# A change to a kernel

A Trainium2 kernel in raw Bass. Each change is traced through the code before it is run; then its result is given, and at the end why.

## The inputs

From the reference program:

~~~python
D_MODEL = 1024
BATCH = 1
SEQ = 256
DEPTH = 1
HG_HEADS = 8
HG_KEY_DIM = 128
HG_VAL_DIM = D_MODEL // HG_HEADS
HG_KEY = HG_HEADS * HG_KEY_DIM
HG_VAL = HG_HEADS * HG_VAL_DIM
HG_CHUNK = 64
SG_GROUPS = 8
SG_GROUP_DIM = 64
SG_WIDTH = SG_GROUPS * SG_GROUP_DIM
SG_CHUNK = 128
FFN_HIDDEN = ((8 * D_MODEL // 3 + 255) // 256) * 256
PLE_DIM = 256
EPS = 1e-6
IN_SPLITS = (HG_KEY, HG_KEY, HG_KEY, HG_VAL, HG_VAL, SG_WIDTH, SG_WIDTH, D_MODEL, D_MODEL)
N_IN = HG_KEY * 3 + HG_VAL * 2 + SG_WIDTH * 2 + D_MODEL * 2
DEPTH_2 = 2
N_MIXERS = 2
FOURIER_GROUPS = 4
FOURIER_GROUP_DIM = D_MODEL // FOURIER_GROUPS
RET_HEADS = 4
RET_QK_DIM = D_MODEL // RET_HEADS
RET_V_DIM = 2 * RET_QK_DIM
RET_CHUNK = 128
ROPE_BASE = 10000.0
D_FF = -(-8 * D_MODEL // (3 * 256)) * 256
_drawn_inputs = setup_inputs
def setup_inputs(seed=0):
    out = dict(first_inputs(seed))
    for name, value in second_inputs(seed + 1).items():
        if name != "x":
            out[name + "_2"] = value
    return out
def setup_inputs(seed=0):
    import zlib
    import numpy as np
    out = dict(_drawn_inputs(seed))
    spreads = {}
    factors = {'sg_b': 2.684,
     'sg_ln_b': 5.742,
     'b_ada_2': 6.359,
     'norm_mix_g_2': 8.0,
     'norm_ffn_g_2': 8.0,
     'final_norm_g_2': 2.824,
     'b_ada_final_2': 4.281}
    for name, (base, spread) in spreads.items():
        noise = np.random.default_rng([zlib.crc32(name.encode()), seed]).standard_normal(out[name].shape)
        drawn = base * np.exp(spread * noise) if base else spread * noise
        out[name] = __import__('jax').numpy.asarray(drawn.astype(out[name].dtype))
    for name, factor in factors.items():
        out[name] = (out[name] * factor).astype(out[name].dtype)
    return out
~~~

## The kernel

This version passes the check below. Parts that the changes do not touch are left out, as marked.

~~~python
from contextlib import ExitStack
import concourse.bass as bass
from concourse import mybir
F32 = mybir.dt.float32
F32R = mybir.dt.float32r
U8 = mybir.dt.uint8
ALU = mybir.AluOpType
ACT = mybir.ActivationFunctionType
AX = mybir.AxisListType
P = 128
S = 256
TT = S // P
D = 1024
KT = D // P
# ... lines 15 to 17 left out
HEADS = 8
HH = HEADS // 2
RH = 4
RV = 512
# ... lines 22 to 28 stand in the diff
STAGES = [("zu", 2), ("zv", 2), ("qa", 2), ("fa", 2), ("ba", 2), ("zi", 4), ("zg", 4),
          ("qb", 2), ("fb", 2), ("bb", 2), ("ga", 4), ("gb", 4), ("wb", 2), ("wa", 4),
          ("wout", 4), ("ple", 1), ("ffn0", 2 * GROUPS), ("down0", GROUPS), ("pleg", 4),
          ("fo", 4), ("ffn1", 2 * GROUPS), ("down1", GROUPS), ("rva", 4), ("rq", 4), ("rk", 4), ("rvb", 4),
          ("rg", 8), ("ro", 8), ("ffn2", 2 * GROUPS), ("down2", GROUPS)]
W0 = {}
NW = 0
for _name, _n in STAGES:
    W0[_name] = NW
# ... lines 38 to 40 left out
BANKS = 4
# ... lines 42 to 63 left out
ORDER = stream_order()
# ... lines 65 to 72 left out
def plan_psum():
    use, u = {}, 0
    for name, n in [("zu", 1), ("zv", 1), ("qa", 1), ("fa", 1), ("ba", 1), ("zi", 2), ("zg", 2),
                    ("qb", 1), ("fb", 1), ("bb", 1), ("ga", 2), ("gb", 2), ("wb", 2), ("wa", 2),
                    ("wout", 2), ("ffn0", GROUPS), ("down0", 2), ("pleg", 2),
                    ("fo", 2), ("ffn1", GROUPS), ("down1", 2), ("rva", 2), ("rq", 2), ("rk", 2), ("rvb", 2),
                    ("rg", 4), ("ro", 2), ("ffn2", GROUPS), ("down2", 2)]:
# ... lines 80 to 86 stand in the diff
             ("h0", GROUPS, "split"), ("tx", 4, "split"),
             ("norm2", 2, "norm"), ("dft1", 4, "split"),
             ("norm2b", 2, "norm"), ("rows0", 2, "row_copied"), ("dft1b", 4, "split"),
             ("norm3", 4, "norm"), ("h1", GROUPS, "split"), ("rows1", 2, "row_copied"),
             ("norm4", 4, "norm"), ("sc", 4, "sc_read"), ("rows2", 2, "row_copied"),
             ("av", 8, "av_read"), ("ty", 8, "split"), ("norm5", 4, "norm"),
             ("h2", GROUPS, "split"), ("rows3", 2, "row_copied"), ("rows4", 2, "row_copied"), ("rows5", 2, "row_copied")]
    for name, n, kind in table:
        jobs[name] = k
        for _ in range(n):
# ... lines 97 to 100 left out
            sem = {"norm": ("norm_read", "norm_act")[half], "split": "lo_done"}.get(kind, kind)
# ... lines 102 to 108 left out
USE, JOB, RELEASE, SPLIT = plan_psum()
def tile_job(name, t, half=0):
    if name == "norm0":
        return JOB[name] + 2 * half + t
    return (JOB[name + "b"] if name in ("norm1", "norm2") and t else JOB[name] + 2 * t) + half
PIECES = 4
# ... lines 115 to 117 left out
RQ = {}
NRQ = 0
for _name, _n in [("norm0", 2), ("ln", 2), ("pva", 2), ("pvb", 2), ("mix", 4), ("ffn", 2),
                  ("norm2", 2), ("norm3", 2), ("norm4", 2), ("av", 8), ("norm5", 2), ("norm6", 2)]:
    RQ[_name] = NRQ
# ... lines 123 to 126 left out
def program(nc, stream, x, pT, cols, rows, sg_wT, masks, ident, dft, rot, decay, out):
    with ExitStack() as ctx:
        base = (nc.sbuf_base + 255) // 256 * 256
        def sb(name, kb, shape, dt=F32):
            return nc.alloc_sbuf_tensor_at(name, shape, dt, offset=int(base + kb * 1024))
        raw = sb("raw", 0, [P, RAW, 2048])
        w_hi = sb("w_hi", 24, [P, WS, 2048], F32R)
        w_lo = sb("w_lo", 56, [P, WS, 2048], F32R)
        ht = [sb("ht_hi", 96, [P, KT, S], F32R), sb("ht_lo", 104, [P, KT, S], F32R)]
        gt = [sb("gt_hi", 112, [P, FT, S], F32R), sb("gt_lo", 134, [P, FT, S], F32R)]
        xres = sb("xres", 156, [P, TT, D])
        xn = sb("xn", 164, [P, TT, D])
        idn = sb("idn", 172, [P, P])
        ones_r = sb("ones", 172.5, [P, P], F32R)
        ones = ones_r[:].bitcast(F32)
# ... lines 142 to 144 left out
        lbt = sb("lbt", 174.75, [P, 5, 16])
        expo = sb("expo", 175.125, [P, 4])
        st = sb("st", 175.25, [P, NRQ, 3, 4])
        bn = sb("bn", 177, [P, 2, 6])
# ... lines 149 to 154 stand in the diff
        zg = sb("zg", 185.25, [P, TT, D])
        hgrow = sb("hgrow", 201.25, [P, 2, 512])
        msk = sb("msk", 205.25, [P, 8, P], U8)
        sgw = sb("sgw", 185.25, [P, HEADS, P])
        vg = sb("vg", 189.25, [P, TT, 512])
        lnrow = sb("lnrow", 193.25, [P, 2, 512])
        qf = sb("qf", 112, [P, HH, S])
# ... lines 162 to 200 left out
        pair = [ctx.enter_context(nc.psum_tensor(f"pair{i}", [P, 2, 512], F32)) for i in range(2)]
        tp = [ctx.enter_context(nc.psum_tensor(f"tp{i}", [P, 512], F32)) for i in range(BANKS)]
        warm = tp[BANKS - 1]
        sems = {}
        def sem(name):
            if name not in sems:
                sems[name] = ctx.enter_context(nc.semaphore(name))
# ... lines 208 to 214 stand in the diff
        half_ready = sem("half_ready")
        evac = [sem("evac0"), sem("evac1")]
        tp_done = sem("tp_done")
        t_hi = sem("t_hi")
        lo_done = sem("lo_done")
        norm_read = sem("norm_read")
        norm_act = sem("norm_act")
        crow_in = sem("crow_in")
        ss_done = sem("ss_done")
        ms_done = sem("ms_done")
        rstd_done = sem("rstd_done")
        xn_done = sem("xn_done")
        x_ready = sem("x_ready")
        x_in = [sem("x_in0"), sem("x_in1")]
# ... lines 229 to 273 left out
        def colv(name, i, n=1):
            return col[:, COLS[name] + i:COLS[name] + i + n]
        def mixed(gr):
            return pair[(USE["fo"] + gr // 2) % 2][:, gr % 2, :]
        def at_least(eng, s, value):
            if value > 0:
                eng.wait_ge(s, value)
# ... lines 281 to 296 stand in the diff
            for n, (t, a, b) in enumerate([(0, 0, D)] + [(1, a, b) for a, b in LAST]):
                sp.wait_ge(out_ready, n + 1)
                sp.dma_start(out[t, :, a:b], outb[:, t, a:b]).then_inc(out_done, 16)
            sp.wait_ge(out_done, 64)
        @block.gpsimd
        def _(pool):
# ... lines 303 to 306 left out
            def rsqrt(q, n=1, w=1):
                for r in range(q, q + n):
                    pool.wait_ge(ms_done, r + 1)
                    g.tensor_tensor(st[:, r, 2, 0:w], st[:, r, 1, 0:w], expo[:, 0:w], ALU.pow).then_inc(rstd_done, 1)
# ... lines 311 to 313 left out
            pool.dma_start(lnrow[:, 0, :], rows[0:1, 0:512].to_broadcast([P, 512])).then_inc(sgu_in, 16)
            pool.dma_start(lnrow[:, 1, :], rows[0:1, 512:1024].to_broadcast([P, 512])).then_inc(sgu_in, 16)
            pool.wait_ge(hi_done, pieces_done(5))
            pool.dma_start(crow[:], rows[4:5, :].to_broadcast([P, D])).then_inc(crow_in, 16)
            pool.dma_start(hgrow[:].rearrange("p a b -> p (a b)"), rows[1:2, :].to_broadcast([P, D])).then_inc(hg_in, 16)
# ... lines 319 to 322 left out
            pool.wait_ge(tp_done, JOB["ta"] + 4)
            pool.dma_start(prow[:].rearrange("p a b -> p (a b)"),
                           rows[2:4, :].rearrange("(o a) b -> o (a b)", o=1).to_broadcast([P, 2 * D])).then_inc(prow_in, 16)
            for t in range(TT):
                pool.wait_ge(tp_done, JOB["tm"] + 2 * t + 2)
                pool.dma_start(xres[:, t, :], x[:, t, :]).then_inc(x_again[t], 16)
# ... lines 329 to 336 left out
            pool.wait_ge(tp_done, JOB["rows1"] + 2)
# ... lines 338 to 344 left out
        def _(pe):
            def passes(a, b):
                return [(a[1], b[0]), (a[0], b[0]), (a[0], b[1])]
            wsp = (w_hi, w_lo)
            def wait_chunk(w):
                pe.wait_ge(raw_done, pieces_done(AT_RAW["w", w]))
            def claim_pair(use):
                if use >= 2:
                    wait_evac(pe, use - 2)
            def claim(k):
# ... lines 355 to 361 stand in the diff
                                       b[:, w % WS, k * 512:(k + 1) * 512],
                                       start=(c == 0 and k == 0 and n == 0), stop=(c == 1 and k == 3 and n == 2))
                if t == TT - 1:
                    mm.then_inc(w_used, 1)
# ... lines 366 to 371 left out
            def wide(w, use):
                for c in range(2):
                    wide_chunk(w + c, use, c)
# ... lines 375 to 385 left out
            def turned_head(w, use, norm, split):
                for c in range(4):
                    wait_chunk(w + c)
                    if c < 2:
                        wait_split(split, c + 1)
                    if c % 2 == 0:
                        claim_pair(use + c // 2)
                    wide_part(w + c, use + c // 2, c % 2, 0)
                    if c == 2:
                        norm()
                for c in range(4):
                    if c < 2:
                        wait_split(split, 3 + c)
                    wide_part(w + c, use + c // 2, c % 2, 1)
# ... lines 400 to 422 left out
            def outer_by_pieces(w, n, use, src, before, after):
                def part(c, t, a0, b0, dst, first=0):
# ... lines 425 to 466 left out
            def turn(k, srcs):
                claim(k)
                for n, a in enumerate(srcs):
                    mm = pe.transpose(tp[k % BANKS][:, n * P:(n + 1) * P], a, idn[:])
                mm.then_inc(tp_done, 1)
            def turn_tile(name, src, t, ready, n):
                def go():
                    pe.wait_ge(ready, n)
                    for half in range(2):
                        turn(tile_job(name, t) + half,
                             [src[:, t, (4 * half + k) * P:(4 * half + k + 1) * P] for k in range(4)])
                return go
# ... lines 479 to 493 left out
            def ffn(name, jobs, norm, split):
                turned_head(W0[name], USE[name], norm, split)
                hidden(name, jobs, 0)
                for j in range(FIRST, GROUPS):
                    wide(W0[name] + 2 * j, USE[name] + j)
                    hidden(name, jobs, j - 1)
            def down(name, jobs, after, last=False):
# ... lines 501 to 503 left out
                after = {(0, 1): lambda: hidden(name.replace("down", "ffn"), jobs, GROUPS - 1), **after}
# ... lines 505 to 523 left out
            def levels(half, name):
                job = JOB["pa" if half == 0 else "pb"]
                for lv in range(8):
# ... lines 527 to 530 left out
                    for s in range(2):
# ... lines 532 to 536 left out
                        mm.then_inc(tp_done, 1)
            def across(half):
# ... lines 539 to 541 left out
                for s in range(2):
# ... lines 543 to 548 left out
                    mm.then_inc(tp_done, 1)
            def values(half):
                pe.wait_ge(sem("p_copied"), 16 * half + 16)
                pe.wait_ge(sem("off_copied"), 2 * half + 2)
                for t in range(TT):
                    k = JOB["pva" if half == 0 else "pvb"] + t
                    claim(k)
                    for hd in range(HH):
                        for s in range(2):
                            mm = pe.matmul(tp[k % BANKS][:, hd * P:(hd + 1) * P], at[:, s, hd, t * P:(t + 1) * P],
                                           vv[:, s, (HH * half + hd) * P:(HH * half + hd + 1) * P],
                                           start=(s == 0), stop=(s == 1))
                    mm.then_inc(tp_done, 1)
# ... lines 562 to 570 stand in the diff
                    piece = PIECES * c + k + 1
                    if t == 0:
                        pe.wait_ge(hi_done, piece)
                    if k == 0:
# ... lines 575 to 587 stand in the diff
                    mm.then_inc(w_used, 1)
            def keep_warm(n):
# ... lines 590 to 605 stand in the diff
                    if name == "ba" and c == 0:
                        pe.wait_ge(ln_done, 2)
                        pe.wait_ge(sgu_in, 48)
                        for t in range(TT):
                            k = JOB["sgu"] + t
# ... lines 611 to 614 left out
                            mm.then_inc(tp_done, 1)
# ... lines 616 to 630 left out
            outer(W0["wb"], 2, USE["wb"], lambda part, k, t: bt[part][:, t, k * P:(k + 1) * P],
                  after={(0, 0): lambda: across(1), (1, 0): lambda: values(1),
                         (0, 1): turn_tile("ta", zg, 0, a_out, 3)})
            outer(W0["wa"], 4, USE["wa"], tiles(gt),
                  before={(0, 0): lambda: wait_split("ta", 2), (0, 1): lambda: wait_split("ta", 4)},
                  after={(1, 0): turn_tile("ta", zg, 1, a_out, 4),
                         (0, 1): turn_tile("tm", ga, 0, merged, 1)})
# ... lines 638 to 651 stand in the diff
                    k = JOB[name] + gr
                    if gr % 2 == 0:
                        wait_split(normed, 1 + gr // 2)
                    claim(k)
                    for d in range(2):
                        for n, (a, b) in enumerate(passes(ht, cs)):
                            mm = pe.matmul(tp[k % BANKS][:, 0:2 * HALF].rearrange("p (a b) -> p a b", a=2),
# ... lines 659 to 661 left out
                    mm.then_inc(tp_done, 1)
            def tokens(name, t, groups):
                for gr in groups:
                    wait_split(name, gr + 1)
                    for m in range(2):
                        for part in range(2):
                            for o, (a, b) in enumerate(passes(tt, cs)):
                                mm = pe.matmul(mixed(gr)[:, m * S:(m + 1) * S],
                                               a[:, t, gr, part * HALF + m:part * HALF + m + P],
                                               b[:, t, (2 - m) * part * S:((2 - m) * part + 1) * S],
                                               start=(t == 0 and m == 0 and part == 0 and o == 0),
                                               stop=(t == 1 and m == 1 and part == 1 and o == 2))
                    if t:
                        mm.then_inc(mix_done, 1)
            features("dft1", 0, "norm2")
# ... lines 677 to 694 stand in the diff
            for c in range(4):
                wide_chunk(W0["rvb"] + c, USE["rvb"] + c // 2, c % 2)
                if c == 1:
                    pe.wait_ge(rot_done, 4)
                if c:
                    for hd in ((), (0,), (1, 2), (3,))[c]:
# ... lines 701 to 706 left out
                        mm.then_inc(tp_done, 1)
            gate_rows("rows2", 3, dgb)
            def turn_head(hd):
                pe.wait_ge(y_done, hd + 1)
                for t in range(TT):
                    turn(JOB["ty"] + 2 * hd + t, [gg[:, t, (4 * hd + k) * P:(4 * hd + k + 1) * P] for k in range(4)])
            for c in range(8):
                wide_chunk(W0["rg"] + c, USE["rg"] + c // 2, c % 2)
                if c == 0:
                    wait_evac(pe, USE["rvb"])
                    wait_evac(pe, USE["rvb"] + 1)
                    pe.wait_ge(ar_done, RH)
                if c < RH:
                    for t in range(TT):
                        k = JOB["av"] + 2 * c + t
                        claim(k)
                        for s in range(2):
                            for n, (a, b) in enumerate([(ar_lo, vr_hi[:, s, c * RV:(c + 1) * RV]),
                                                        (ar_hi, vr_hi[:, s, c * RV:(c + 1) * RV]), (ar_hi, vr_lo[c][:, s, :])]):
                                mm = pe.matmul(tp[k % BANKS][:], a[:, c, s, t * P:(t + 1) * P], b,
                                               start=(s == 0 and n == 0), stop=(s == 1 and n == 2))
                        mm.then_inc(tp_done, 1)
                elif c > RH:
                    turn_head(c - RH - 1)
# ... lines 731 to 738 stand in the diff
        def _(act):
            sc = nc.scalar
            act.dma_start(idn[:], ident).then_inc(idn_in, 16)
            act.dma_start(col[:], cols).then_inc(col_in, 16)
            def split_hi(w):
# ... lines 744 to 749 left out
                sc.activation(w_hi[:, w % WS, :], raw[:, n % RAW, :], ACT.Copy).then_inc(hi_done, 1)
# ... lines 751 to 754 left out
            def evacuate(dst, use, func, scale=1.0, last=True):
                ins = sc.activation(dst, pair[use % 2][:], func, scale=scale)
                if last:
                    ins.then_inc(evac[use % 2], 1)
            def hi(k, dst, src=None):
                if src is None:
                    at_least(act, tp_done, k + 1)
                    src = tp[k % BANKS][:]
                sc.activation(dst, src, ACT.Copy).then_inc(t_hi, 1)
            def norm_squares(q, t, n_x):
                act.wait_ge(x_ready, n_x) if n_x else act.wait_ge(x_in[t], 16)
                sc.activation(xn[:, t, :], xres[:, t, :], ACT.Square, accum_out=st[:, q, 0, 0:1]).then_inc(ss_done, 1)
            def norm_scaled(name, t, scale, shift, dst, half=1):
                k = tile_job(name, t, half)
                act.wait_ge(tp_done, k + 1)
                if k in SPLIT:
                    at_least(act, lo_done, SPLIT[k] - 1)
                for m in range(4):
                    f = 4 * half + m
                    ins = sc.activation(dst[:, m * P:(m + 1) * P], tp[k % BANKS][:, m * P:(m + 1) * P], ACT.Identity,
                                        scale=scale[:, f:f + 1], bias=0.0 if shift is None else shift[:, f:f + 1])
                ins.then_inc(sem(RELEASE[k][0]), 1)
            def norm_hi(name, t, half):
                k = tile_job(name, t, half)
                act.wait_ge(sem(RELEASE[k][0]), RELEASE[k][1])
                hi(k, ht[0][:, 4 * half:4 * half + 4, t * P:(t + 1) * P],
                   hb[:, k % 2, :].rearrange("p (k s) -> p k s", k=4))
# ... lines 782 to 785 left out
            def post_squares(q, t, w, use, halves):
# ... lines 787 to 790 left out
                sc.activation(xn[:, t, :].rearrange("p (a b) -> p a b", a=2), pair[(use + t) % 2][:], ACT.Square,
                              accum_out=st[:, q, 0, 0:1]).then_inc(ss_done, 1)
# ... lines 793 to 816 left out
            def across(half):
                for s in range(2):
# ... lines 819 to 822 left out
                    sc.activation(at[:, s, :, (1 - s) * P:(2 - s) * P], tp[k % BANKS][:].rearrange("p (a b) -> p a b", a=HH),
                                  ACT.Copy).then_inc(sem("off_copied"), 1)
            def value_squares(half):
                for t in range(TT):
                    k = JOB["pva" if half == 0 else "pvb"] + t
                    act.wait_ge(tp_done, k + 1)
                    if half:
                        act.wait_ge(a_out, 2)
                    sc.activation(osq[:, t, :], tp[k % BANKS][:], ACT.Square).then_inc(pv_sq, 1)
# ... lines 832 to 834 left out
            def ffn(name, jobs):
                w, use = W0[name], USE[name]
                for j in range(GROUPS):
                    pair_ready(w + 2 * j + 1)
                    if j >= 2:
                        act.wait_ge(tp_done, JOB[jobs] + j - 1)
                    sc.activation(prod[:, j % 2, :, :], pair[(use + j) % 2][:, :, 0:256], ACT.Silu).then_inc(silu_done, 1)
                    if j:
                        hidden_his(jobs, j - 1)
                    tick(w + 2 * j)
                    tick(w + 2 * j + 1)
            def _two(a, k):
                act.wait_ge(tp_done, k + 1)
                return a.rearrange("p (a b) -> p a b", a=2)
            def gate_rows(name, row):
                for half in range(2):
                    k = JOB[name] + half
# ... lines 852 to 887 stand in the diff
                tick(W0[q])
                if half:
                    act.wait_ge(tp_done, JOB["offa"] + 2)
# ... lines 891 to 893 left out
                sc.activation(qf[:], pair[USE[q] % 2][:].rearrange(as4, b=2), ACT.Silu).then_inc(evac[USE[q] % 2], 1)
                if half == 0:
                    act.wait_ge(crow_in, 16)
                    sc.activation(crow[:], crow[:], ACT.Silu).then_inc(ca_done, 1)
# ... lines 898 to 904 left out
                sc.activation(kf[:], pair[USE[f] % 2][:].rearrange(as4, b=2), ACT.Sigmoid, scale=-1.0).then_inc(evac[USE[f] % 2], 1)
# ... lines 906 to 912 left out
                sc.activation(kb[:], pair[USE[b] % 2][:].rearrange(as4, b=2), ACT.Sigmoid, scale=-1.0).then_inc(evac[USE[b] % 2], 1)
# ... lines 914 to 925 left out
            def gated_chunks(half, name0, plan):
                for lv in range(8):
                    w = W0[name0] + lv
                    if lv % 2 == 1:
                        pair_ready(w)
                        dst, func = plan[lv // 2]
# ... lines 932 to 967 left out
                norm_scaled("norm1", 0, colv("ffn_pre", 0, 8), None, hb[:, tile_job("norm1", 0, half) % 2, :], half)
# ... lines 969 to 1085 left out
            for n, (a, b) in enumerate(LAST):
                act.wait_ge(x_ready, 14 + n)
                sc.activation(xn[:, 1, a:b], xres[:, 1, a:b], ACT.Square,
                              accum_out=st[:, RQ["norm6"] + 1, 0, n:n + 1]).then_inc(ss_done, 1)
        @block.vector
        def _(dve):
# ... lines 1092 to 1097 left out
            def as_f32(a):
                return a.bitcast(F32)
            whi32 = as_f32(w_hi[:])
            ht32, gt32, tt32 = as_f32(ht[0][:]), as_f32(gt[0][:]), as_f32(tt[0][:])
# ... lines 1102 to 1108 left out
            def ada(a):
                n = AT_RAW["a", a]
                wait_landed(dve, n)
                for half in range(2):
                    src = raw[:, n % RAW, half * D:(half + 1) * D]
                    ins = v.scalar_tensor_tensor(out=src, in0=src, scalar=1.0, in1=crow[:], op0=ALU.mult, op1=ALU.mult,
                                                 accum_out=mod[:, 2 * a + half:2 * a + half + 1])
# ... lines 1116 to 1120 left out
            def ready(use, t, w, halves):
# ... lines 1122 to 1125 left out
            def mean(q):
                dve.wait_ge(ss_done, SS[q])
                v.tensor_scalar(st[:, q, 1, 0:1], st[:, q, 0, 0:1], 1.0 / D, EPS, ALU.mult, ALU.add).then_inc(ms_done, 1)
            def mean_square(q):
                mean(q)
                dve.wait_ge(rstd_done, q + 1)
            def two(a):
                return a.rearrange("p (a b) -> p a b", a=2)
            def norm(q, t, before=None):
# ... lines 1135 to 1138 left out
            def scaled(name, t, scale, shift, dst, half=0):
                k = tile_job(name, t, half)
                dve.wait_ge(tp_done, k + 1)
                if k in SPLIT:
                    at_least(dve, lo_done, SPLIT[k] - 1)
                for m in range(4):
                    f = 4 * half + m
                    ins = v.tensor_scalar(dst[:, m * P:(m + 1) * P], tp[k % BANKS][:, m * P:(m + 1) * P],
                                          scale[:, f:f + 1], None if shift is None else shift[:, f:f + 1],
                                          ALU.mult, *(() if shift is None else (ALU.add,)))
                ins.then_inc(sem(RELEASE[k][0]), 1)
            def norm_lo(name, t, half):
                k = tile_job(name, t, half)
                dve.wait_ge(t_hi, SPLIT[k] + 1)
                where = (slice(None), slice(4 * half, 4 * half + 4), slice(t * P, (t + 1) * P))
                v.tensor_tensor(ht[1][where], hb[:, k % 2, :].rearrange("p (k s) -> p k s", k=4), ht32[where],
                                ALU.subtract).then_inc(lo_done, 1)
# ... lines 1156 to 1166 left out
            def turned(k, dst, hi32, q, t):
                where = (slice(None), slice(4 * q, 4 * q + 4), slice(t * P, (t + 1) * P))
# ... lines 1169 to 1193 left out
            def gate_diagonals(gate, read=None, dg=dg):
# ... lines 1195 to 1200 left out
                for part in range(2):
                    ins = v.tensor_tensor(dg[part][:], idn[:].unsqueeze(1).to_broadcast([P, KT, P]),
# ... lines 1203 to 1207 left out
            def ffn(name, jobs):
                w, use = W0[name], USE[name]
                for j in range(GROUPS):
                    dve.wait_ge(silu_done, GROUPS * int(name[-1]) + j + 1)
                    v.tensor_tensor(prod[:, j % 2, :, :], prod[:, j % 2, :, :], pair[(use + j) % 2][:, :, 256:512],
                                    ALU.mult).then_inc(evac[(use + j) % 2], 1)
                    if j:
                        hidden_los(jobs, j - 1)
                    if j >= ADA_FIRST:
                        ada(ADA_AT[w + 2 * j - 1])
                    tick(w + 2 * j)
                    tick(w + 2 * j + 1)
            def head_gates(half, read_banks):
                q, f, b = ("qa", "fa", "ba") if half == 0 else ("qb", "fb", "bb")
                def keys(d, name, kx):
                    wait_evac(dve, USE[name])
                    for hd in range(HH):
                        n = 8 * d + HH * half + hd
                        ins = v.tensor_scalar(kx[:, hd, :], kx[:, hd, :], lbt[:, 0, n:n + 1], None, ALU.mult)
                    return ins
                def gates(d, fx):
                    for hd in range(HH):
                        n = 8 * d + HH * half + hd
                        ins = v.tensor_scalar(fx[:, hd, :], fx[:, hd, :], lbt[:, 0, n:n + 1], lbt[:, 4, n:n + 1],
# ... lines 1232 to 1275 left out
            def take_scores(half, lv):
                for s in range(2):
                    k = JOB["pa" if half == 0 else "pb"] + 2 * lv + s
                    dve.wait_ge(tp_done, k + 1)
                    n = RELEASE[k][1]
                    if n > 2:
                        dve.wait_ge(sem("p_copied"), n - 2)
                    v.copy_predicated(at[:, s, :, s * P:(s + 1) * P], msk[:, lv:lv + 1, :].to_broadcast([P, HH, P]),
                                      tp[k % BANKS][:].rearrange("p (a b) -> p a b", a=HH)).then_inc(sem("p_copied"), 1)
            def head_squares(half, t):
# ... lines 1286 to 1288 left out
                v.tensor_scalar(st[:, q, 1, :], st[:, q, 0, :], 1.0 / P, EPS, ALU.mult, ALU.add).then_inc(ms_done, 1)
            def head_outputs(half, t):
                q = RQ["pva" if half == 0 else "pvb"] + t
                k = JOB["pva" if half == 0 else "pvb"] + t
                dve.wait_ge(rstd_done, q + 1)
                at_least(dve, a_out, 2 * half)
                v.tensor_tensor(on[:, t, :].rearrange("p (a b) -> p a b", a=HH),
                                tp[k % BANKS][:].rearrange("p (a b) -> p a b", a=HH),
                                st[:, q, 2, :].unsqueeze(2).to_broadcast([P, HH, P]), ALU.mult).then_inc(sem("pv_read"), 1)
                dve.wait_ge(zg_done, half + 1)
                dve.wait_ge(sem("pv_read"), 2 * half + t + 1)
                z = zg[:, t, half * 512:(half + 1) * 512]
                v.tensor_tensor(z, z, on[:, t, :], ALU.mult).then_inc(a_out, 1)
            def lo_piece(w, q):
# ... lines 1303 to 1338 stand in the diff
            link(v.reciprocal(lbt[:, 2, :], lbt[:, 1, :]))
            link(v.tensor_tensor(lbt[:, 3, :], lbt[:, 1, :], lbt[:, 2, :], ALU.mult))
            link(v.tensor_tensor(lbt[:, 4, :], lbt[:, 3, :], lbt[:, 3, :], ALU.subtract))
# ... lines 1342 to 1344 left out
            wait_evac(dve, USE["zv"])
            dve.wait_ge(sgu_in, 48)
            for t in range(TT):
# ... lines 1348 to 1350 left out
                v.tensor_scalar(st[:, q, 1, 0:1], mv[:, t, 1:2], EPS, None, ALU.add).then_inc(ms_done, 1)
                dve.wait_ge(rstd_done, q + 1)
                link(v.tensor_scalar(vg[:, t, :], vg[:, t, :], mv[:, t, 0:1], st[:, q, 2, 0:1], ALU.subtract, ALU.mult))
                link(v.tensor_tensor(vg[:, t, :], vg[:, t, :], lnrow[:, 0, :], ALU.mult))
                v.tensor_tensor(vg[:, t, :], vg[:, t, :], lnrow[:, 1, :], ALU.add).then_inc(ln_done, 1)
                tick(3 + t)
            tick(5)
            def gate_positions():
                for t in range(TT):
                    k = JOB["sgu"] + t
                    dve.wait_ge(tp_done, k + 1)
                    v.tensor_tensor(vg[:, t, :].rearrange("p (a b) -> p a b", a=8), tp[k % BANKS][:].rearrange("p (a b) -> p a b", a=8),
                                    colv("sg_b", 0, 8).unsqueeze(2).to_broadcast([P, 8, 64]), ALU.add).then_inc(sem("sgu_read"), 1)
            def gate_u():
                for t in range(TT):
                    dve.wait_ge(sem("sgu_read"), t + 1)
# ... lines 1367 to 1540 left out
            for n, name in enumerate(("rq", "rk")):
                dst = qr if n == 0 else kr
# ... lines 1543 to 1578 left out
            def gated_head(hd):
                dve.wait_ge(sem("av_read"), 2 * hd + 2)
                wait_evac(dve, USE["rg"] + hd)
                for t in range(TT):
                    z = gg[:, t, hd * RV:(hd + 1) * RV]
                    ins = v.tensor_tensor(z, z, yr[t][:, hd * RV:(hd + 1) * RV], ALU.mult)
# ... lines 1585 to 1649 left out
            for n, (a, b) in enumerate(LAST):
# ... lines 1651 to 1660 left out
                else:
                    c = 0 if final else n + 1
                    ins = v.scalar_tensor_tensor(out=st[:, q, 1, c:c + 1], in0=st[:, q, 0, n:n + 1], scalar=1.0 / D,
# ... lines 1664 to 1673 left out
def kernel(**inputs):
# ... lines 1675 to 1712 left out
    for half, h in enumerate("ab"):
# ... lines 1714 to 1718 left out
    stream = np.stack([(weights if kind == "w" else adas)[n] for kind, n in ORDER])
    def columns(a):
        return a.reshape(-1, P).T
    table = np.concatenate([columns(get(n).reshape(-1)) for n in (
# ... lines 1723 to 1762 left out
~~~

## The check

Each version is built for the chip and then run in the instruction-level simulator with its race detector on. The run must end, and the outputs must be finite and agree with the reference within bounds. A version can fail by a data race, a semaphore race, a deadlock, NaN or inf, wrong values, a read of memory that it has not written, or a refusal by the build. The simulator fills memory that was never written with NaN and refuses most reads of bytes that still belong to an earlier tile.

## Change 1, to the kernel above

~~~diff
--- before.py
+++ after.py
@@ -22,7 +22,7 @@
 EPS = 1e-6
 LAST = ((0, 512), (512, 768), (768, 1024))
 TINY = 1.1754943508222875e-38
-WARM = 16
+WARM = 11
 RAW = 3
 WS = 4
 GROUPS = FT // 2
@@ -80,7 +80,7 @@
         use[name] = u
         u += n
     jobs, release, split, counts, splits, k = {}, [], {}, {}, 0, 0
-    table = [("norm0", 4, "norm"), ("sgu", 2, "sgu_read"), ("pa", 16, "p_copied"),
+    table = [("norm0", 4, "norm"), ("rstd", 1, "rows_read"), ("sgu", 2, "sgu_read"), ("pa", 16, "p_copied"),
              ("offa", 2, "off_copied"), ("pva", 2, "pv_read"), ("tb", 2, "split"), ("pb", 16, "p_copied"),
              ("offb", 2, "off_copied"), ("pvb", 2, "pv_read"), ("ta", 4, "split"),
              ("tm", 4, "split"), ("norm1", 2, "norm"), ("ple", 4, "ple_read"), ("norm1b", 2, "norm"),
@@ -149,6 +149,9 @@
         mv = sb("mv", 177.125, [P, 2, 2])
         crow = sb("crow", 177.25, [P, D])
         hb = sb("hb", 181.25, [P, 2, 512])
+        hx = [sb("hx_hi", 112, [P, KT, S], F32R), sb("hx_lo", 120, [P, KT, S], F32R)]
+        xg = sb("xg", 128, [P, KT, S])
+        rr = sb("rr", 136, [P, TT, P])
         ga = sb("ga", 156, [P, TT, D])
         gb = sb("gb", 193.25, [P, TT, D])
         vv = sb("vv", 164, [P, TT, D])
@@ -208,7 +211,10 @@
             return sems[name]
         landed = [sem(f"landed{i}") for i in range(RAW)]
         first_in = [sem(f"first_in{q}") for q in range(PIECES)]
-        xn_half = sem("xn_half")
+        next_in = [sem(f"next_in{q}") for q in range(PIECES)]
+        rr_done = sem("rr_done")
+        hn_hi = sem("hn_hi")
+        hn_done = sem("hn_done")
         raw_done = sem("raw_done")
         hi_done = sem("hi_done")
         w_used = sem("w_used")
@@ -281,16 +287,21 @@
         def wait_evac(eng, use):
             eng.wait_ge(evac[use % 2], use // 2 + 1)
         def wait_landed(eng, n):
-            eng.wait_ge(landed[n % RAW], 16 * (n // RAW + (n % RAW > 0)))
+            eng.wait_ge(landed[n % RAW], 16 * (n // RAW + (n % RAW > 1)))
         block = ctx.enter_context(nc.Block())
         @block.sync
         def _(sp):
+            def piece(n, q, sem):
+                part = slice(q * 512, (q + 1) * 512)
+                sp.dma_start(raw[:, n, part], stream[n][:, part]).then_inc(sem[q], 16)
             sp.dma_start(xres[:, 0, :], x[:, 0, :]).then_inc(x_in[0], 16)
+            piece(0, 0, first_in)
             sp.dma_start(xres[:, 1, :], x[:, 1, :]).then_inc(x_in[1], 16)
+            for q in range(1, PIECES):
+                piece(0, q, first_in)
             for q in range(PIECES):
-                sp.dma_start(raw[:, 0, q * 512:(q + 1) * 512], stream[0][:, q * 512:(q + 1) * 512]).then_inc(first_in[q], 16)
-            for n in range(1, RAW):
-                sp.dma_start(raw[:, n, :], stream[n]).then_inc(landed[n], 16)
+                piece(1, q, next_in)
+            sp.dma_start(raw[:, 2, :], stream[2]).then_inc(landed[2], 16)
             for n in range(RAW, NRAW):
                 sp.wait_ge(raw_done, pieces_done(n - RAW))
                 sp.dma_start(raw[:, n % RAW, :], stream[n]).then_inc(landed[n % RAW], 16)
@@ -355,7 +366,7 @@
                 if k >= BANKS:
                     name, value = RELEASE[k - BANKS]
                     pe.wait_ge(sem(name), value)
-            def wide_part(w, use, c, t):
+            def wide_part(w, use, c, t, ht=ht):
                 for k in range(4):
                     for n, (a, b) in enumerate(passes(ht, wsp)):
                         mm = pe.matmul(pair[use % 2][:, t, :], a[:, 4 * c + k, t * P:(t + 1) * P],
@@ -562,9 +573,9 @@
             pe.wait_ge(consts, 1)
             for n in range(WARM):
                 pe.matmul(warm[:, 384:512], ones[:], ones[:], start=(n == 0), stop=(n == WARM - 1))
-            def first_tile(t, half, ready, n):
-                pe.wait_ge(ready, n)
-                turn(tile_job("norm0", t, half), [xn[:, t, (4 * half + k) * P:(4 * half + k + 1) * P] for k in range(4)])
+            def first_tile(t, half):
+                pe.wait_ge(x_in[t], 16)
+                turn(tile_job("norm0", t, half), [xres[:, t, (4 * half + k) * P:(4 * half + k + 1) * P] for k in range(4)])
             def first_part(c, t, after={}):
                 n = SPLIT[tile_job("norm0", t, c)] + 1
                 for k in range(4):
@@ -575,13 +586,13 @@
                         pe.wait_ge(t_hi, n)
                     out = pair[USE["zu"] % 2][:, t, :]
                     ki, tk, wk = 4 * c + k, slice(t * P, (t + 1) * P), slice(k * 512, (k + 1) * 512)
-                    pe.matmul(out, ht[0][:, ki, tk], w_hi[:, c, wk], start=(c == 0 and k == 0), stop=False)
+                    pe.matmul(out, hx[0][:, ki, tk], w_hi[:, c, wk], start=(c == 0 and k == 0), stop=False)
                     if t == 0:
                         pe.wait_ge(raw_done, piece)
-                    pe.matmul(out, ht[0][:, ki, tk], w_lo[:, c, wk], start=False, stop=False)
+                    pe.matmul(out, hx[0][:, ki, tk], w_lo[:, c, wk], start=False, stop=False)
                     if k == 0:
                         pe.wait_ge(lo_done, n)
-                    mm = pe.matmul(out, ht[1][:, ki, tk], w_hi[:, c, wk], start=False, stop=(c == 1 and k == 3))
+                    mm = pe.matmul(out, hx[1][:, ki, tk], w_hi[:, c, wk], start=False, stop=(c == 1 and k == 3))
                     if k in after:
                         after[k]()
                 if t == TT - 1:
@@ -590,16 +601,24 @@
                 for _ in range(n):
                     pe.matmul(warm[:, 384:512], ones[:], ones[:], start=True, stop=True)
             def next_halves():
-                first_tile(1, 0, xn_half, 2)
-                first_tile(0, 1, xn_done, 1)
+                first_tile(1, 0)
+                first_tile(0, 1)
+            def raw_wide(w, use):
+                for c in range(2):
+                    wait_chunk(w + c)
+                    for t in range(TT):
+                        wide_part(w + c, use, c, t, hx)
             pe.wait_ge(idn_in, 16)
-            first_tile(0, 0, xn_half, 1)
+            first_tile(0, 0)
             keep_warm(8)
             first_part(0, 0, after={0: next_halves})
-            first_part(0, 1, after={1: lambda: first_tile(1, 1, xn_done, 2)})
+            first_part(0, 1, after={1: lambda: first_tile(1, 1)})
             first_part(1, 0)
             first_part(1, 1)
-            wide(W0["zv"], USE["zv"])
+            pe.wait_ge(rr_done, 1)
+            turn(JOB["rstd"], [rr[:, t, :] for t in range(TT)])
+            raw_wide(W0["zv"], USE["zv"])
+            pe.wait_ge(hn_done, 1)
             for name in ("qa", "fa", "ba"):
                 for c in range(2):
                     feat(W0[name] + c, USE[name], c)
@@ -638,14 +657,14 @@
             outer(W0["wout"], 4, USE["wout"], tiles(ht),
                   before={(0, 0): lambda: wait_split("tm", 2), (0, 1): lambda: wait_split("tm", 4)},
                   after={(1, 0): turn_tile("tm", ga, 1, merged, 2),
-                         (2, 1): turn_tile("norm1", xn, 0, xn_done, 3)})
+                         (2, 1): turn_tile("norm1", xn, 0, xn_done, 1)})
             embed()
-            ffn("ffn0", "h0", turn_tile("norm1", xn, 1, xn_done, 4), "norm1")
+            ffn("ffn0", "h0", turn_tile("norm1", xn, 1, xn_done, 2), "norm1")
             down("down0", "h0", after={(GROUPS - 2, 1): turn_tile("tx", xres, 0, x_ready, 3)})
             outer(W0["pleg"], 4, USE["pleg"], tiles(ht),
                   before={(0, 0): lambda: wait_split("tx", 2), (0, 1): lambda: wait_split("tx", 4)},
                   after={(2, 0): turn_tile("tx", xres, 1, x_ready, 4),
-                         (2, 1): turn_tile("norm2", xn, 0, xn_done, 5)})
+                         (2, 1): turn_tile("norm2", xn, 0, xn_done, 3)})
             pe.wait_ge(cs_done, 1)
             def features(name, t, normed):
                 for gr in range(4):
@@ -677,18 +696,18 @@
             wait_evac(pe, USE["pleg"])
             wait_evac(pe, USE["pleg"] + 1)
             tokens("dft1", 0, (0, 1))
-            turn_tile("norm2", xn, 1, xn_done, 6)()
+            turn_tile("norm2", xn, 1, xn_done, 4)()
             tokens("dft1", 0, (2, 3))
             gate_rows("rows0", 1)
             features("dft1b", 1, "norm2b")
             tokens("dft1b", 1, range(4))
             outer(W0["fo"], 4, USE["fo"], tiles(ht),
                   before={(c, 0): lambda c=c: pe.wait_ge(mix_lo, max(c + 1, 2)) for c in range(4)},
-                  after={(1, 1): turn_tile("norm3", xn, 0, xn_done, 7)})
-            ffn("ffn1", "h1", turn_tile("norm3", xn, 1, xn_done, 8), "norm3")
+                  after={(1, 1): turn_tile("norm3", xn, 0, xn_done, 5)})
+            ffn("ffn1", "h1", turn_tile("norm3", xn, 1, xn_done, 6), "norm3")
             down("down1", "h1", after={(4, 1): lambda: gate_rows("rows1", 2),
-                                       (GROUPS - 3, 1): turn_tile("norm4", xn, 0, xn_done, 9)})
-            turned_head(W0["rva"], USE["rva"], turn_tile("norm4", xn, 1, xn_done, 10), "norm4")
+                                       (GROUPS - 3, 1): turn_tile("norm4", xn, 0, xn_done, 7)})
+            turned_head(W0["rva"], USE["rva"], turn_tile("norm4", xn, 1, xn_done, 8), "norm4")
             for name in ("rq", "rk"):
                 for c in range(4):
                     feat(W0[name] + c, USE[name] + c // 2, c % 2)
@@ -731,8 +750,8 @@
             outer(W0["ro"], 8, USE["ro"], tiles(gt),
                   before={(0, 0): lambda: wait_split("ty", 2), (2, 0): lambda: wait_split("ty", 4),
                           (4, 0): lambda: wait_split("ty", 6), (6, 0): lambda: wait_split("ty", 8)},
-                  after={(0, 1): lambda: turn_head(RH - 1), (5, 1): turn_tile("norm5", xn, 0, xn_done, 11)})
-            ffn("ffn2", "h2", turn_tile("norm5", xn, 1, xn_done, 12), "norm5")
+                  after={(0, 1): lambda: turn_head(RH - 1), (5, 1): turn_tile("norm5", xn, 0, xn_done, 9)})
+            ffn("ffn2", "h2", turn_tile("norm5", xn, 1, xn_done, 10), "norm5")
             down("down2", "h2", after={(2, 1): lambda: gate_rows("rows3", 4), (GROUPS - 3, 0): lambda: gate_rows("rows4", 5, dgb),
                                        (GROUPS - 2, 0): lambda: gate_rows("rows5", 6)}, last=True)
         @block.scalar
@@ -852,36 +871,53 @@
                     act.wait_ge(tp_done, k + 1)
                     sc.activation(row[:, half * 512:(half + 1) * 512], tp[k % BANKS][:], ACT.Copy).then_inc(sem("row_copied"), 1)
             def hi_piece(w, q):
-                act.wait_ge(first_in[q], 16) if w == 0 else wait_landed(act, w)
+                act.wait_ge((first_in, next_in)[w][q], 16)
                 sc.activation(w_hi[:, w, q * 512:(q + 1) * 512], raw[:, w, q * 512:(q + 1) * 512],
                               ACT.Copy).then_inc(hi_done, 1)
             def first_scaled(half):
+                k = tile_job("norm0", 1, half)
+                act.wait_ge(tp_done, k + 1)
                 act.wait_ge(col_in, 16)
-                norm_scaled("norm0", 1, colv("mix_pre", 0, 8), None, hb[:, tile_job("norm0", 1, half) % 2, :], half)
+                for m in range(4):
+                    f = 4 * half + m
+                    ins = sc.activation(xg[:, f, P:2 * P], tp[k % BANKS][:, m * P:(m + 1) * P], ACT.Identity,
+                                        scale=colv("mix_pre", f), bias=0.0)
+                ins.then_inc(sem(RELEASE[k][0]), 1)
+            def raw_hi(t, half):
+                k = tile_job("norm0", t, half)
+                act.wait_ge(sem(RELEASE[k][0]), RELEASE[k][1])
+                where = (slice(None), slice(4 * half, 4 * half + 4), slice(t * P, (t + 1) * P))
+                hi(k, hx[0][where], xg[where])
+            def scaled_gelu(dst, use):
+                act.wait_ge(rstd_done, RQ["norm0"] + 2)
+                for t in range(TT):
+                    ins = sc.activation(dst[:, t, :], pair[use % 2][:, t, :], ACT.Gelu, scale=st[:, RQ["norm0"] + t, 2, 0:1])
+                ins.then_inc(evac[use % 2], 1)
             norm_squares(RQ["norm0"], 0, 0)
-            norm_squares(RQ["norm0"] + 1, 1, 0)
             hi_piece(0, 0)
-            norm_hi("norm0", 0, 0)
+            raw_hi(0, 0)
             for q in range(1, PIECES):
                 hi_piece(0, q)
             first_scaled(0)
-            norm_hi("norm0", 1, 0)
+            raw_hi(1, 0)
+            raw_hi(0, 1)
             for q in range(PIECES):
                 hi_piece(1, q)
-            norm_hi("norm0", 0, 1)
             first_scaled(1)
-            norm_hi("norm0", 1, 1)
+            raw_hi(1, 1)
             for w in range(2, WS):
                 split_hi(w)
+            act.wait_ge(sem("rows_read"), 1)
+            sc.activation(ht[0][:], xg[:], ACT.Copy).then_inc(hn_hi, 1)
             act.wait_ge(lb_e, 1)
             sc.activation(lbt[:, 1, :], lbt[:, 0, :], ACT.Exp).then_inc(lb_e, 1)
             tick(0)
             pair_ready(1)
-            evacuate(u[:], USE["zu"], ACT.Gelu)
+            scaled_gelu(u, USE["zu"])
             tick(1)
             tick(2)
             pair_ready(3)
-            evacuate(vg[:], USE["zv"], ACT.Gelu)
+            scaled_gelu(vg, USE["zv"])
             tick(3)
             def head_gates(half):
                 q, f, b = ("qa", "fa", "ba") if half == 0 else ("qb", "fb", "bb")
@@ -1303,36 +1339,51 @@
                 part = slice(q * 512, (q + 1) * 512)
                 dve.wait_ge(hi_done, PIECES * w + q + 1)
                 v.tensor_tensor(w_lo[:, w, part], raw[:, w, part], whi32[:, w, part], ALU.subtract).then_inc(raw_done, 1)
-            def first_norm(t, half, done):
-                part = slice(half * 512, (half + 1) * 512)
-                v.tensor_scalar(xn[:, t, part], xres[:, t, part], st[:, RQ["norm0"] + t, 2, 0:1], None,
-                                ALU.mult).then_inc(done, 1)
+            hx32 = as_f32(hx[0][:])
             def first_scaled(half):
                 k = tile_job("norm0", 0, half)
-                scaled("norm0", 0, colv("mix_pre", 0, 8), None, hb[:, k % 2, :], half)
-                dve.wait_ge(norm_read, RELEASE[k][1])
-            mean_square(RQ["norm0"])
-            first_norm(0, 0, xn_half)
-            first_norm(0, 1, xn_done)
+                dve.wait_ge(tp_done, k + 1)
+                for m in range(4):
+                    f = 4 * half + m
+                    ins = v.tensor_scalar(xg[:, f, 0:P], tp[k % BANKS][:, m * P:(m + 1) * P], colv("mix_pre", f), None, ALU.mult)
+                ins.then_inc(sem(RELEASE[k][0]), 1)
+            def raw_lo(t, half):
+                k = tile_job("norm0", t, half)
+                dve.wait_ge(t_hi, SPLIT[k] + 1)
+                where = (slice(None), slice(4 * half, 4 * half + 4), slice(t * P, (t + 1) * P))
+                v.tensor_tensor(hx[1][where], xg[where], hx32[where], ALU.subtract).then_inc(lo_done, 1)
+            q = RQ["norm0"]
             dve.wait_ge(col_in, 16)
             first_scaled(0)
-            mean(RQ["norm0"] + 1)
             lo_piece(0, 0)
-            dve.wait_ge(rstd_done, RQ["norm0"] + 2)
-            first_norm(1, 0, xn_half)
-            norm_lo("norm0", 0, 0)
-            for q in range(1, PIECES):
-                lo_piece(0, q)
-            first_norm(1, 1, xn_done)
-            norm_lo("norm0", 1, 0)
+            raw_lo(0, 0)
+            mean(q)
+            lo_piece(0, 1)
             first_scaled(1)
+            lo_piece(0, 2)
+            lo_piece(0, 3)
+            raw_lo(1, 0)
+            dve.wait_ge(x_in[1], 16)
+            v.scalar_tensor_tensor(out=xn[:, 1, :], in0=xres[:, 1, :], scalar=1.0, in1=xres[:, 1, :], op0=ALU.mult, op1=ALU.mult,
+                                   accum_out=st[:, q + 1, 0, 0:1]).then_inc(ss_done, 1)
             lo_piece(1, 0)
-            norm_lo("norm0", 0, 1)
-            for q in range(1, PIECES):
-                lo_piece(1, q)
-            norm_lo("norm0", 1, 1)
+            raw_lo(0, 1)
+            mean(q + 1)
+            for p in range(1, PIECES):
+                lo_piece(1, p)
+            raw_lo(1, 1)
+            dve.wait_ge(rstd_done, q + 2)
+            for t in range(TT):
+                ins = v.tensor_scalar(rr[:, t, :], ones[:], st[:, q + t, 2, 0:1], None, ALU.mult)
+            ins.then_inc(rr_done, 1)
             split_lo(2)
+            k = JOB["rstd"]
+            dve.wait_ge(tp_done, k + 1)
+            v.tensor_tensor(xg[:], xg[:], tp[k % BANKS][:, 0:S].unsqueeze(1).to_broadcast([P, KT, S]),
+                            ALU.mult).then_inc(sem("rows_read"), 1)
             split_lo(3)
+            dve.wait_ge(hn_hi, 1)
+            v.tensor_tensor(ht[1][:], xg[:], ht32[:], ALU.subtract).then_inc(hn_done, 1)
             gamma = colv("gamma", 0, 16)
             v.tensor_tensor(lbt[:, 0, :], gamma, gamma, ALU.subtract).then_inc(lb_e, 1)
             dve.wait_ge(lb_e, 2)
~~~

### Trace

1. The hunks in diff order.
   - WARM goes from 16 to 11.
   - A job `rstd` (kind `rows_read`) goes in after `norm0`, shifting later jobs by one.
   - New SBUF names are `hx` (112 to 128), `xg` (128 to 136) and `rr` (136 to 137).
   - Semaphores `next_in`, `rr_done`, `hn_hi`, `hn_done` are added and `xn_half` goes.
   - `wait_landed` counts `n % RAW > 1`. SP loads raw slot 1 in four pieces.
   - `wide_part` takes `ht`. `first_tile` transposes `xres`, and `first_part` reads `hx`.
   - PE adds the `rstd` turn, `raw_wide` and the wait on `hn_done`. Waits on `xn_done` drop by 2.
   - ACT and DVE prologues are rewritten: `raw_hi`, `scaled_gelu`, `raw_lo`, squares of tile 1 on DVE, `rr`, a rescale of `xg`, and a split into `ht`.

2. DMA counts. Slots 0 and 1 do not increment `landed` in the first round. n=2: 16*(0+1)=16, matching `landed[2]`. n=3: 16*(1+0)=16, the first increment on `landed[0]`. n=4: 16, the first on `landed[1]`. n=5: 32. For n=0 and n=1, `hi_piece` waits `(first_in, next_in)[w][q]` at 16, with one DMA per semaphore, and `lo_piece` follows through `hi_done`. The reload of slot 1 by n=4 waits `raw_done`. Counts agree.

3. Job order and banks. `norm0` occupies jobs 0 to 3: (t,half) = (0,0),(1,0),(0,1),(1,1). PE issues `first_tile(0,0)`, then `next_halves` (jobs 1, 2), then job 3 from `first_part(0,1)`, then `rstd` as 4 and `sgu` as 5 and 6. `tp_done` increments in the same order. Job 4 uses `tp[0]`, and `claim(4)` waits the release of job 0, by DVE `first_scaled(0)`. Job 8 also uses `tp[0]` and waits `rows_read` 1, given after the DVE read. The warm matmuls use `tp[3]`, and the last printed ones precede job 3 on PE. Later printed uses go through `JOB`, `k % BANKS` and `RELEASE`, so they shift together.

4. Does the shift disturb `hb[:, k % 2]`? `norm0` no longer uses `hb`. Jobs `norm1` are k, k+1 and `norm1b` k+6, k+7, so relative parity is unchanged. SPLIT indices count only norm and split jobs, and `rstd` is not printed as either.

5. Can the prologue deadlock?
   - PE job 0 needs `x_in[0]` and `idn_in`. DVE `first_scaled(0)` needs `tp_done` 1 and releases job 0. ACT does squares, `hi_piece(0,0)`, then `raw_hi(0,0)` gives `t_hi` 1.
   - DVE `lo_piece(0,0)` gives `raw_done` 1 and `raw_lo(0,0)` gives `lo_done` 1. PE finishes k=0 of `first_part(0,0)` and issues jobs 1 and 2.
   - DVE `mean(q)` needs `ss_done` 1 from ACT. `first_scaled(1)` needs `tp_done` 3, now met. ACT `first_scaled(0)` needs `tp_done` 2, and `raw_hi(1,0)` gives `t_hi` 2. `raw_hi(0,1)` needs the DVE release of job 2, which stands before DVE's `raw_lo(1,0)`.
   - DVE then gives `lo_done` 2. PE's `first_part(0,1)` waits that at k=0 and at k=1 issues job 3, which ACT's `first_scaled(1)` awaits. `lo_piece(1,0)` needs `hi_done` 5, given before that ACT wait. No cycle.

6. End of the prologue: PE waits `rr_done` after `first_part(1,1)`. DVE reaches it after `raw_lo(1,1)`, with `t_hi` 4 already supplied, and after `rstd_done` 2 from Pool. DVE waits `tp_done` 5 only after `rr_done`. ACT's `rows_read` wait follows `split_hi(2)` and `split_hi(3)`, which need raw slots whose release does not come from `rows_read`. DVE's `split_lo(3)` needs ACT's `hi_done`, issued earlier. `hn_hi` then `hn_done` lead to `lb_e`, which ACT awaits after `hn_hi`. It closes.

7. Sharing of `ss_done`: ACT increments for row 0 and DVE for row 1. `mean(q)` waits for 1 and stands ahead of the DVE increment in DVE's queue, so only ACT can meet it. `mean(q + 1)` waits for the second. The next ACT square belongs to `mix`, far behind `hn_done`. The Trainium skill warns that a Vector accumulator read immediately by the same engine may be stale; here the increment and the wait in `mean` separate them.

8. Data on `xg`. DVE writes tile 0 halves and ACT writes tile 1 halves, in disjoint columns. `raw_hi` waits the matching RELEASE for both, its own engine's included. `raw_lo` waits `t_hi`, which follows that release. The in-place rescale could overwrite bytes ACT still reads: but DVE has passed `t_hi` for job 3, so all four `raw_hi` reads have completed. ACT's copy waits `rows_read`, and DVE's subtract waits `hn_hi`. ACT is the last other-engine reader, and DVE awaited it.

9. Is `ones` initialised for DVE, with no `consts` wait printed there? PE waits `consts` before its warm matmuls, then produces `tp_done`, which DVE awaited much earlier. Ordered transitively. `rr[:, t, :]` is 128 wide and the later instruction signals; the DVE queue is strict FIFO per the Trainium skill's ScalarE/VectorE queue statement, though completion visibility for the first write needs the later one to finish, the held pipeline giving this in order.

10. Meaning: `rr[s, j] = rstd[s]`, so its transpose holds rstd of token s in column s on every partition. `tp[k][:, 0:S]` broadcast over KT multiplies feature-major `xg = g*x`, giving the normalised input. For `zu`, `zv` the output partitions are tokens, so `scale=st[:, RQ["norm0"] + t, 2, 0:1]` is per row, and scaling before Gelu equals the earlier linear path. ACT waits `rstd_done` 2. One PSUM input per DVE instruction and fp32 operands: legal.

11. Overlays. `hx`, `xg`, `rr` lie in `gt` space and partly under `qf` (112 to 116). The `qf` write follows the `qa` matmuls, which follow PE's `hn_done` wait and all `hx` reads. `rr` is read by the PE turn before that. `xn[:,1]` scratch is a DVE write before `hn_done`, so `vv` writers follow. The placements of `u` and others in lines 162 to 200 are left out; `u` is one written while `zv` still reads `hx`. The printed spans leave exactly 4 KiB at 197.25 free, beside `lnrow` and `hgrow`, but this is not proof.

12. `ht` users: `hn_done` precedes `qa`, and DVE's `hn_hi` wait covers the high part. `raw_wide` waits chunks, and all `lo_done` up to 4 were met in `first_part(1,1)`. `zv` is use 1, needing no pair claim. `w_used` still increments at t=1 of each chunk.

13. `xn_done` lost exactly two increments from `first_norm`. The printed waits 3..12 became 1..10, two per norm for norm1 to norm5. No other wait on it is printed.

14. Weighing: the riskiest new access is the in-place rescale of `xg`, closed against ACT's reads by `dve.wait_ge(t_hi, SPLIT[k] + 1)` in `raw_lo(1, 1)`. Remaining doubt is in unseen overlays of 112 to 137 and unseen uses of `keep_warm`. No printed line yields a fault; the forecast is a pass.

Verdict before the run: it passes the check (chance of passing: 82 in 100).

### Result

The version passed the check. It also gave the right result on a Trainium2 chip.

## Why change 1 passed

A near version deadlocked:

~~~text
DeadlockException: Deadlock detected!
simulate(): machine quiescent with 11 timeline(s) still parked — deadlock:
  Core 0: PE waits for DVE, DVE waits for ACT, ACT waits for PE.
  Core 0: PE is stuck at I-2457 (EventSemaphore, just before kernel.py:481): xn_done (Sem129) is 1 and must be >= 3. DVE I-8771 (TensorScalarPtr, kernel.py:1486) would add 1, but comes 9 instructions after I-8754, where DVE is stuck; 8 more instructions would add to it.
[cut]
~~~

From that version to this one:

~~~diff
--- before.py
+++ after.py
@@ -658,12 +658,12 @@
                   before={(0, 0): lambda: wait_split("tm", 2), (0, 1): lambda: wait_split("tm", 4)},
                   after={(1, 0): turn_tile("tm", ga, 1, merged, 2),
-                         (2, 1): turn_tile("norm1", xn, 0, xn_done, 3)})
+                         (2, 1): turn_tile("norm1", xn, 0, xn_done, 1)})
             embed()
-            ffn("ffn0", "h0", turn_tile("norm1", xn, 1, xn_done, 4), "norm1")
+            ffn("ffn0", "h0", turn_tile("norm1", xn, 1, xn_done, 2), "norm1")
             down("down0", "h0", after={(GROUPS - 2, 1): turn_tile("tx", xres, 0, x_ready, 3)})
             outer(W0["pleg"], 4, USE["pleg"], tiles(ht),
                   before={(0, 0): lambda: wait_split("tx", 2), (0, 1): lambda: wait_split("tx", 4)},
                   after={(2, 0): turn_tile("tx", xres, 1, x_ready, 4),
-                         (2, 1): turn_tile("norm2", xn, 0, xn_done, 5)})
+                         (2, 1): turn_tile("norm2", xn, 0, xn_done, 3)})
             pe.wait_ge(cs_done, 1)
             def features(name, t, normed):
@@ -697,5 +697,5 @@
             wait_evac(pe, USE["pleg"] + 1)
             tokens("dft1", 0, (0, 1))
-            turn_tile("norm2", xn, 1, xn_done, 6)()
+            turn_tile("norm2", xn, 1, xn_done, 4)()
             tokens("dft1", 0, (2, 3))
             gate_rows("rows0", 1)
@@ -704,9 +704,9 @@
             outer(W0["fo"], 4, USE["fo"], tiles(ht),
                   before={(c, 0): lambda c=c: pe.wait_ge(mix_lo, max(c + 1, 2)) for c in range(4)},
-                  after={(1, 1): turn_tile("norm3", xn, 0, xn_done, 7)})
-            ffn("ffn1", "h1", turn_tile("norm3", xn, 1, xn_done, 8), "norm3")
+                  after={(1, 1): turn_tile("norm3", xn, 0, xn_done, 5)})
+            ffn("ffn1", "h1", turn_tile("norm3", xn, 1, xn_done, 6), "norm3")
             down("down1", "h1", after={(4, 1): lambda: gate_rows("rows1", 2),
-                                       (GROUPS - 3, 1): turn_tile("norm4", xn, 0, xn_done, 9)})
-            turned_head(W0["rva"], USE["rva"], turn_tile("norm4", xn, 1, xn_done, 10), "norm4")
+                                       (GROUPS - 3, 1): turn_tile("norm4", xn, 0, xn_done, 7)})
+            turned_head(W0["rva"], USE["rva"], turn_tile("norm4", xn, 1, xn_done, 8), "norm4")
             for name in ("rq", "rk"):
                 for c in range(4):
@@ -751,6 +751,6 @@
                   before={(0, 0): lambda: wait_split("ty", 2), (2, 0): lambda: wait_split("ty", 4),
                           (4, 0): lambda: wait_split("ty", 6), (6, 0): lambda: wait_split("ty", 8)},
-                  after={(0, 1): lambda: turn_head(RH - 1), (5, 1): turn_tile("norm5", xn, 0, xn_done, 11)})
-            ffn("ffn2", "h2", turn_tile("norm5", xn, 1, xn_done, 12), "norm5")
+                  after={(0, 1): lambda: turn_head(RH - 1), (5, 1): turn_tile("norm5", xn, 0, xn_done, 9)})
+            ffn("ffn2", "h2", turn_tile("norm5", xn, 1, xn_done, 10), "norm5")
             down("down2", "h2", after={(2, 1): lambda: gate_rows("rows3", 4), (GROUPS - 3, 0): lambda: gate_rows("rows4", 5, dgb),
                                        (GROUPS - 2, 0): lambda: gate_rows("rows5", 6)}, last=True)
~~~

The easiest break is a count far from the edit. The old prologue raised `xn_done` twice, in `first_norm(0, 1, xn_done)` and `first_norm(1, 1, xn_done)`; both are gone, since PE now transposes `xres` directly. Every later absolute wait must fall by 2. The passing lines do so: `turn_tile("norm1", xn, 0, xn_done, 1)`, up to `turn_tile("norm5", xn, 1, xn_done, 10)`.

The near version kept 3 to 12. Its message says `xn_done` "is 1 and must be >= 3". The 1 is likely norm1's tile 0, so the stuck wait is likely the old one for that same tile. DVE I-8771 would add the next, but it stands behind I-8754, where DVE waits for ACT, and ACT waits for PE. One present, I-8771 and 8 more make 10 in all, so the old waits for 11 and 12 could not be met either. The rule, from code and message: where nothing clears or lowers the semaphore, a `wait_ge` value counts all its earlier increments, so removing producers shifts every later wait on that semaphore.

Against ACT's four reads, the `xg` rescale in place is kept right by `dve.wait_ge(t_hi, SPLIT[k] + 1)` in `raw_lo(1, 1)`; DVE's own reads of `xg` in `raw_lo` are covered by `rr_done`, which PE awaits before the `rstd` turn, and DVE's `tp_done` wait after it. ACT's copy waits for `rows_read`, and PE reads `ht` only after `hn_done`. Both versions carry these lines unchanged, so the near run does not show what would happen without them.

The trace in hindsight. The forecast was right. Step 13 decided it: two increments removed, ten waits lowered by 2, as the message's total of ten increments confirms.

Step 9 is false in "the held pipeline giving this in order": both `rr` writes start in quadrant 0 with inputs in quadrant 0, so the skill's model does not hold the second.

Step 11 is false in "leave exactly 4 KiB at 197.25 free": `gb` spans 193.25 to 201.25.

Step 11's doubt about where `u` lies, and the unseen overlays of 112 to 137, rested on left-out lines; the simulator pass shows no clash there, and the chip run gave a right result. Step 7's claim on the next ACT square also rests on left-out lines.

To carry over. When a change removes instructions that raised a semaphore, recount every later absolute wait on that semaphore, on every engine, against the increments that remain.
